# A change to a kernel

A Trainium2 kernel in raw Bass. Each change is traced through the code before it is run; then its result is given, and at the end why.

## The inputs

From the reference program:

~~~python
D_MODEL = 1024
BATCH = 1
SEQ = 256
DEPTH = 2
GRID_W = 64
CTX_LEN = 256
HEAD_DIM = 64
N_SLOTS = D_MODEL // HEAD_DIM
CONV_CH = D_MODEL // 2
CONV_W = 3
NA_HEADS = N_SLOTS // 2
NA_ROWS = 8
NA_COLS = 16
SWA_HEADS = N_SLOTS // 2
SWA_KV_HEADS = max(1, SWA_HEADS // 4)
SWA_WINDOW = 128
BLOCK = 128
DIFF_HEADS = N_SLOTS // 4
D_FF = 256 * math.ceil(8 * D_MODEL / 3 / 256)
N_EXPERTS = 8
TOP_K = 2
D_FF_EXPERT = D_FF // 2
ROPE_THETA = 10000.0
EPS = 1e-6
NEG = -1e30
N_EVEN = (DEPTH + 1) // 2
N_ODD = DEPTH // 2
NA_W = NA_HEADS * HEAD_DIM
EV_Q = 3 * CONV_CH + NA_W
EV_KV = 2 * NA_W
EV_OUT = CONV_CH + NA_W
C_Q = SWA_HEADS * HEAD_DIM
C_KV = SWA_KV_HEADS * HEAD_DIM
D_QK = DIFF_HEADS * 2 * HEAD_DIM
D_V = DIFF_HEADS * 2 * HEAD_DIM
OD_Q = C_Q + D_QK
OD_KV = 2 * C_KV + D_QK + D_V
OD_OUT = C_Q + D_V
DEPTH_2 = 1
A_HEAD_DIM = 64
A_HEADS_PER_GROUP = 4
A_GROUPS = ((128, 1), (512, 4), (2048, 16))
A_HEADS = A_HEADS_PER_GROUP * len(A_GROUPS)
B_HEADS = 8
B_NOPE = 64
def setup_inputs(seed=0):
    out = dict(first_inputs(seed))
    for name, value in second_inputs(seed + 1).items():
        if name != "x":
            out[name + "_2"] = value
    return out
def setup_inputs(seed=0):
    import zlib
    import numpy as np
    out = dict(_drawn_inputs(seed))
    spreads = {}
    factors = {'ev_q_g': 8.0,
     'ev_k_g': 8.0,
     'ev_rpb': 8.0,
     'od_cq_g': 8.0,
     'od_ck_g': 8.0,
     'od_sink': 8.0,
     'od_dq_g': 8.0,
     'od_dk_g': 5.448,
     'od_lam_q1': 3.032,
     'od_lam_k2': 5.406,
     'b_gate_2': 8.0,
     'mla_q_norm_2': 3.251,
     'od_subln_g': 3.112}
    for name, (base, spread) in spreads.items():
        noise = np.random.default_rng([zlib.crc32(name.encode()), seed]).standard_normal(out[name].shape)
        drawn = base * np.exp(spread * noise) if base else spread * noise
        out[name] = jnp.asarray(drawn.astype(out[name].dtype))
    for name, factor in factors.items():
        out[name] = (out[name] * factor).astype(out[name].dtype)
    return out
~~~

## The kernel

This version passes the check below. Parts that the changes do not touch are left out, as marked.

~~~python
import itertools
import math
from collections import Counter
from contextlib import ExitStack
import numpy as np
import concourse.bass as bass
from concourse import mybir
F32 = mybir.dt.float32
R32 = mybir.dt.float32r
U32 = mybir.dt.uint32
I32 = mybir.dt.int32
ALU = mybir.AluOpType
# ... lines 13 to 54 left out
def constants():
# ... lines 56 to 73 left out
    col = np.arange(64)
# ... lines 75 to 82 left out
    for dil in (1, 4, 16):
        masks.append((dist % dil == 0) & (dist // dil <= 64))
# ... lines 85 to 106 left out
JOINT = {
# ... lines 108 to 115 left out
    "ff_v": ("fth", "fhl", "rt", "tsq", "thl"), "ff_a": ("fsil", "fhh", "trl", "thh"),
# ... lines 117 to 126 left out
class Book:
    def __init__(self):
        self.at, self.now, self.sems, self.counting, self.by = {}, Counter(), {}, True, {}
    def did(self, name, *key, by=1):
        sem = SEM_OF.get(name, name)
        self.now[sem] += by
        if self.counting:
            assert (name, *key) not in self.at, (name, key)
            assert self.by.setdefault(sem, self.engine) == self.engine, (name, sem)
            self.at[name, *key] = sem, self.now[sem]
        assert self.at[name, *key] == (sem, self.now[sem]), (name, key)
# ... lines 138 to 155 left out
class Weight:
    def __init__(self, name, shape, at=None, turned=False):
        self.name, self.at, self.turned = name, [(0, n) for n in shape] if at is None else at, turned
    def __getitem__(self, idx):
        idx = idx if isinstance(idx, tuple) else (idx,)
        spans, out = list(self.at), []
        for span in spans:
            if isinstance(span, int):
                out.append(span)
# ... lines 165 to 167 left out
            if isinstance(want, int):
                out.append(a + want)
            else:
                lo, hi, _ = want.indices(b - a)
                out.append((a + lo, a + hi))
# ... lines 173 to 183 left out
        at = [p for p in self.at if not (isinstance(p, tuple) and isinstance(p[0], tuple))]
# ... lines 185 to 188 left out
class Packed:
    def __init__(self):
        self.start, self.size, self.blocks = {}, Counter(), {}
    def place(self, w):
        key = w.key()
        if key not in self.start:
# ... lines 195 to 200 left out
            self.blocks.setdefault(w.name, []).append(w)
# ... lines 202 to 215 left out
def _build(nc, ctx, I, cst_d, scr_d, out_d, packed):
# ... lines 217 to 219 left out
    FIRST, LAST = 16512, 229344
    def cols(name, col, n, dt=F32, parts=128):
        assert FIRST + 4 * (col + n) <= LAST, (name, col + n)
        return nc.alloc_sbuf_tensor_at(name, [parts, n], dt, offset=FIRST + 4 * col)[:, :]
    class Region:
# ... lines 225 to 228 left out
            x = cols(f"{self.name}{self.n}_", self.col, n, dt, parts)
            self.col += -(-n // 8) * 8
            return x
        def pair(self, n):
            return self(n, R32), self(n, R32)
        def some(self, count, n):
            return [self(n) for _ in range(count)]
    E0 = Region("keep", 0)
    cst = E0(NCORE)
    ident = cst[:, IDN:IDN + 128]
    H = E0(4 * D)
    h_t = [H[:, t * D:(t + 1) * D] for t in range(4)]
    VT, MODT = E0(256), E0(128)
    GMs, G16 = E0.some(2, 16), E0(128, F32, 16)
    STQ = E0(32, R32).rearrange("p (k v) -> p k v", v=4)
    GBC, SM = E0(2048), E0(384)
    EXPO = E0(8)
    SLOT0 = E0.col
    WORK = SLOT0 + 3 * 4096
    slot_raw, slot_lo, slot_hi, slot_sum = [], [], [], []
    def slot(col):
        s = len(slot_raw)
        slot_raw.append(cols(f"raw{s}_", col, 2048))
        slot_lo.append(cols(f"wlo{s}_", col, 2048, R32))
        slot_hi.append(cols(f"whi{s}_", col + 2048, 2048, R32))
        slot_sum.append(cols(f"wsum{s}_", col + 2048, 2048))
        return s
    for s in range(3):
        slot(SLOT0 + s * 4096)
    CB0 = (LAST - FIRST) // 4 - 2048
    CB = cols("silu_rows", CB0, 2048)
    PS = [ctx.enter_context(nc.psum_tensor(f"ps{i}", [128, 512], F32))[:, :] for i in range(8)]
    LA = Region("in", WORK)
    QT3, KT3 = v3(LA.pair(2048), 4), v3(LA.pair(2048), 4)
    V = LA(2048)
    V3 = V.rearrange("p (t f) -> p t f", t=4)
    XSa = LA.some(2, 1024)
    CV0 = LA.some(4, 512)
    BREV = LA.some(2, 2048)
    LB0 = LA.col
    AT4a = v3(LA.pair(4096), KT)
    TMa = LA.some(2, 512)
    GC, CUB = LA(1024), LA(516)
    GROW = [GC[:, 0:512], GC[:, 512:1024]]
    TMa.append(GROW[0])
    RP = CUB[:, 0:128]
    PTa = LA.some(2, 512)
    assert LA.col <= CB0
    XQ = [XSa[i // 2][:, (i % 2) * 512:(i % 2 + 1) * 512] for i in range(4)]
    slot_e = [slot(WORK + n) for n in (0, 4096, 14336, 18432, 22528)]
    YNT, Pa = QT3, XQ
    YNa = [BREV[0][:, t * 512:(t + 1) * 512] for t in range(2)]
    LB = Region("att", LB0)
    YC, TMPa = v3(LB.pair(2048), 4), LB.some(4, 512)
    LF = Region("ffn", WORK)
    AT4f = v3(LF.pair(4096), KT)
    LF0 = LF.col
# ... lines 286 to 296 stand in the diff
    TC, TS, LM, LP = A3(512), A3(512), A3(8), A3(128)
    CQ3, DQ3, DK3, CK3 = (v3(A3.pair(n), k) for n, k in ((1024, 4), (1024, 4), (2048, 4), (1024, 2)))
    CV = A3(512).rearrange("p (t f) -> p t f", t=4)
    DV = A3(2048).rearrange("p (t f) -> p t f", t=4)
    AT4o = v3(A3.pair(4096), KT)
    A30 = A3.col
    TMo = A3.some(3, 512)
    assert A3.col <= slot_f_end
    A3.col = A30
    XN, XR, XT, SQ = A3.some(2, 512), A3.some(4, 512), A3.some(2, 512), A3.some(2, 512)
    Po = A3.some(4, 512) + [h_t[t][:, o:o + 512] for t in (2, 3) for o in (0, 512)]
    PTo, YNo = A3.some(2, 512), A3.some(2, 512)
    M = Region("moe", WORK)
    XSP = [M.pair(1024) for _ in range(2)]
    GATE, SELM, RANK = M(16), M(16), M(16)
    LG, MX, IX, MD = M(16), M(16), M(16), M(16)
    IXu, FLG = M(16, U32), M(8, I32)
    SHR = M(16)
    MACC = M.some(2, 1024)
    M0 = M.col
    XSm = M.some(2, 1024)
    XT32 = M(2048).rearrange("p (k t) -> p k t", k=KT)
    M.col = M0
    PM = [v3(M(1024, R32), 8) for _ in range(2)]
    XG = v3(M.pair(1024), KT)
    TMG, SILm, HDm = M.some(2, 512), M.some(2, 512), M.some(2, 512)
    HT = v3(M.pair(1408), 11)
    PTm = [M(256, R32) for _ in range(2)]
    YP = M.pair(1024)
    slot_m = [slot(M.col + s * 4096) for s in range(3)]
    ROUTE = Region("route", CB0 + 2048 - 64 - NMOE)
    RW, CM = ROUTE(64).rearrange("p (k e) -> p k e", k=KT), ROUTE(NMOE)
    assert max(A3.col, M.col + 3 * 4096) <= CB0 + 2048 - 64 - NMOE
    TR = cols("piece", CB0 + 2048 - 64 - NMOE - 512, 512)
    assert M.col + 3 * 4096 <= CB0 + 2048 - 64 - NMOE - 512
    S = Region("mix", WORK)
    PG, BG = S(1024), GBC
    GA = S.some(2, 2048)
    QA, KA, VA = v3(S(1536), 6), v3(S(1536), 6), v3(S(1536), 2)
    QCT, KCT = v3(S.pair(1024), 4), v3(S.pair(512), 2)
    KPE = S(64)
    XRs, RTs, SQs = S.some(3, 512), S.some(2, 384), S.some(2, 512)
    slot_s = slot(S.col)
    S.col += 4096
    S0 = S.col
    AT2s = v3(S.pair(2048), KT)
    XSs, TMs = S.some(2, 1024), S.some(3, 512)
    S.col = S0
    OBT = v3(S.pair(1024), 4)
    S1 = S.col
    QM, KM = v3(S(2048), 8), v3(S(2048), 8)
    VM = VA.rearrange("p t f -> p (t f)")[:, 0:1024].rearrange("p (t f) -> p t f", t=2)
    QTMS = [QA.rearrange("p c t -> p (c t)")[:, t * 768:(t + 1) * 768] for t in range(2)]
    KTMS = [KA.rearrange("p c t -> p (c t)")[:, t * 768:(t + 1) * 768] for t in range(2)]
    YBs = [XRs[i] for i in range(2)]
    assert S.col <= S0 + 6144
    S.col = S0 + 6144
    OAT = v3(S.pair(512), 2)
    Ps, PTs, YA = S.some(4, 256), S.some(2, 256), S.some(2, 256)
    MSK2 = S(1536)
    S.col = S1
# ... lines 358 to 364 left out
    XSt, TMt = T.some(2, 1024), T.some(3, 512)
    T.col = T0
    HIDt = v3(T.pair(32 * 256), 32)
    RLt, YOt, JK = T.some(4, 512), T.some(2, 1024), T(512)
    slot_t = slot(T.col)
    class Tile:
        def __init__(self, src, k, n, slot, prev, gate):
            self.src, self.k, self.n, self.slot, self.prev, self.gate, self.done = src, k, n, slot, prev, gate, None
            self.sums = None
        def raw(self):
            return v3(slot_raw[self.slot][:, 0:self.k * self.n], self.k)
        def lo(self):
            return v3(slot_lo[self.slot][:, 0:self.k * self.n], self.k)
        def hi(self):
            return v3(slot_hi[self.slot][:, 0:self.k * self.n], self.k)
    TILES = []
    lent = {}
# ... lines 382 to 384 left out
    def empties(key, *events):
        if book.counting:
            emptied.setdefault(key, []).extend(events)
    xs_d = [I["x"][0, 0:128, :], I["x"][0, 128:256, :], I["ctx"][0, 0:128, :], I["ctx"][0, 128:256, :]]
    def col(name, k=0):
# ... lines 390 to 412 left out
    def row_free(p):
        return [("rt", ("o", 0), 1, 3)] if p == 5 else [("rt", ("ff2", 1), 1, 3)] if p in (10, 11) else []
# ... lines 415 to 417 left out
    NORM = {
# ... lines 419 to 423 left out
        "o": dict(after=("ff2", 1), free=[("prod", "ff2", 1, 1, 3)], xs_free=[("prod", "ff3", 1, 10, 0)], xs=XSo, tm=TMo, out=AT4o, tiles=4, mod=[
# ... lines 425 to 437 left out
    def normed_lo(N, p):
        return [("nlo", N, p, KT - 2)]
# ... lines 440 to 449 left out
    def ff_free(blk, k, back, name):
        i = blk * 11 + k - back
        return [(name, i // 11, i % 11)] if i >= 0 else []
# ... lines 453 to 461 left out
    def loaded():
        out, held = [], []
        for i, t in enumerate(TILES):
            held.append(i)
# ... lines 466 to 469 left out
    def next_tiles(at, *events):
# ... lines 471 to 473 left out
        while at["tile"] < len(TILES):
            i, t = at["tile"], TILES[at["tile"]]
            if t.gate != at["gate"] or t.slot not in at["slots"] or i >= n + at["ahead"] or (not t.sums and t.prev is not None and t.prev >= min(n - 1, busy)):
# ... lines 477 to 483 left out
    def again(e, at, taken, body):
        outer, before = at["due"], Counter(book.now)
        with e.If(taken == 1):
            at.update(due=outer.inner(), gate="again")
            body(1)
            at.update(due=outer, gate="")
# ... lines 490 to 497 left out
    def h_done(stage, t):
# ... lines 499 to 504 left out
        return [("res", stage, half, t) for half in range(2)]
# ... lines 506 to 542 left out
    def l0_units():
        out = []
        for t in range(4):
            for h in range(8):
# ... lines 547 to 561 left out
                out.append(Unit([(q, keys)], v, t, slice(h * 64, (h + 1) * 64), h == 0, h == 7, t * 8 + h, pre,
# ... lines 563 to 566 left out
    def l1_units():
        out = []
        kv = [(f, "ck", t) for t in range(4) for f in ("ohi", "olo")] + [("cv2", t) for t in range(4)]
        for t in range(2):
            for h in range(8):
# ... lines 572 to 578 left out
                out.append(Unit([(q, keys)], v, t, slice(h * 64, (h + 1) * 64), h == 0, h == 7, [t * 8 + h], pre,
                                sink=SNK[:, h:h + 1]))
        for t in range(2):
            for h in range(4):
                qk = []
                for i in range(2):
                    r = slice(i * 64, i * 64 + 64)
                    qk.append((sub(DQ3, r, h, slice(t * 128, (t + 1) * 128)),
# ... lines 587 to 591 left out
                out.append(Unit(qk, v, 2 + t, slice(h * 128, (h + 1) * 128), h == 0, h == 3, [n, n + 1], pre,
# ... lines 593 to 597 left out
    def dil_units():
# ... lines 599 to 601 left out
        for t in range(2):
            for h in range(12):
# ... lines 604 to 608 left out
                out.append(Unit([(q, keys)], v, (t, g // 2), slice(at, at + 64), h in (0, 8), h == 11, [t * 12 + h], pre))
        return out
    HEADS["a2"] = Heads(dil_units(), 3, Ps, PTs, {(t, 1): (YA[t], 2, OAT, t * 128) for t in range(2)})
    def mla_units():
# ... lines 613 to 615 left out
        for t in range(2):
            for h in range(8):
# ... lines 618 to 620 left out
                out.append(Unit([(q, keys)], v, t, slice(h * 64, (h + 1) * 64), h == 0, h == 7, [t * 8 + h], pre))
        return out
    HEADS["a3"] = Heads(mla_units(), 3, Ps, PTs, {t: (YBs[t], 4, OBT, t * 128) for t in range(2)})
    over = {
        "a0": dict(fresh=[("qhi", "k", 3), ("qlo", "k", 3)], masks=[], out_free=[]),
        "a1": dict(fresh=[("xn_v", "o", 2), ("xn_a", "o", 3), ("res", ("ff2", 1), 1, 3)], masks=[("l1",)], out_free=[]),
# ... lines 627 to 657 left out
    def tensor_program(e):
        due = Due(book)
        state = dict(tile=0, due=due, gate="", sums=iter(()), loads=None, adds=None)
        open_slots, turn_of = [0, 1, 2] + slot_e, Counter()
# ... lines 662 to 667 left out
        def use(src, k, n, gate=""):
            i = state["tile"]
            state["tile"] += 1
            if book.counting:
                s = min(state["loads"] or open_slots, key=lambda s: last_in.get(s, s - 100))
                packed.place(src)
                TILES.append(Tile(src, k, n, s, last_in.get(s), gate))
# ... lines 675 to 679 left out
        def sums(p, jj):
# ... lines 681 to 684 left out
            if book.counting:
                src = W["ada_w"][l, :, o:o + 256].t()
                packed.place(src)
                s = min(state["adds"] or open_slots, key=lambda s: last_in.get(s, s - 100))
                TILES.append(Tile(src, 2, 1024, s, last_in.get(s), ""))
# ... lines 690 to 739 left out
                    consumed(tile, "prod", *key, nt - 1)
            return bs
        def proj_by_token(key, x, nt, K, src, n, ready, ring):
            kc, tiles = 2048 // n, []
            for t in range(nt):
                b = take(ring, *key, t)
                for k in range(K):
                    if t == 0 and k % kc == 0:
                        tiles.append(use(src[k * 128:min(k + kc, K) * 128, :], min(kc, K - k), n))
# ... lines 749 to 756 left out
            consumed(tiles[-1][0], "prod", *key, nt - 1)
# ... lines 758 to 771 left out
            consumed(tile, "prod", *key, (m - 1) // per)
        def feat_halves(parts, x, m, ready, ring, between):
            held = []
            for half in range(2):
# ... lines 776 to 778 left out
                for n, (key, src, f0) in enumerate(parts):
                    if half == 0:
                        held.append((*use(src[:, f0 * 128:(f0 + m) * 128], KT, m * 128),
# ... lines 782 to 792 left out
                        consumed(tile, "prod", *key, m - 1)
# ... lines 794 to 808 left out
                                consumed(tile, "prod", "conv", *key)
# ... lines 810 to 849 left out
                                        consumed(tile, "prod", "od", kind, hf, p)
# ... lines 851 to 938 left out
                    y, nc_ = A.fin[g][:2]
                    b = take(A.ring, "fin", st, g)
                    for s, n in state["due"](("fy", st, g)):
                        e.wait_ge(s, n)
                    for c in range(nc_):
                        m = tr(b[:, c * 128:(c + 1) * 128], y[:, c * 128:(c + 1) * 128])
                    m.then_inc(*done("fin", st, g))
                if i in A.gates:
                    gate_rows(A.gates[i], A.ring)
        def head_turn(key, src, n, ready, ring="8"):
            b = take(ring, "ht", *key)
            for s, n_ in state["due"](*ready):
                e.wait_ge(s, n_)
            for c in range(n):
                m = tr(b[:, c * 128:(c + 1) * 128], src[:, c * 128:(c + 1) * 128])
            m.then_inc(*done("ht", *key))
        first = [(p, hf) for p in (0, 1) for hf in (0, 1)]
        for g, (p, hf) in enumerate(first):
            for kh in (0, 1):
                mod_product(p, hf, kh, "6")
            if g:
                mod_spread(*first[g - 1], "6")
        mod_spread(1, 1, "6")
        if book.counting:
            del open_slots[3:]
        for p in range(2):
            norm_turn("a", p)
        x4 = lambda A: (lambda k, t: sub(A, slice(None), k, slice(t * 128, (t + 1) * 128)))
        rdy = lambda N: (lambda t, k: normed(N, t // 2, k))
        w_ev = W["ev_w_in"][0]
        proj(("l0", "q"), x4(AT4a), 4, KT, w_ev[:, 1536:2048], 512, rdy("a"))
        proj(("l0", "v"), x4(AT4a), 4, KT, w_ev[:, 2560:3072], 512, rdy("a"))
        for t in range(4):
            head_turn(("q", t), XQ[t], 4, [("hn", "q", t)])
        state.update(sums=iter(SUMS[0:2]), loads=(0, 1), adds=(2,))
        proj(("l0", "k"), x4(AT4a), 4, KT, w_ev[:, 2048:2560], 512, rdy("a"))
        state["sums"] = iter(())
        for t in range(4):
            if t == 0:
                fill = convolved()
                advance(fill, 16)
            head_turn(("k", t), XQ[t], 4, [("hn", "k", t)], "o")
        advance(fill, HEADS["a0"].begun - 16)
        attend("a0", fill)
        state.update(loads=None, adds=None)
        y0 = lambda k, t: sub(YC, slice(None), k, slice(t * 128, (t + 1) * 128)) if k < 4 else \
            sub(YNT, slice(None), k - 4, slice(t * 128, (t + 1) * 128))
        r0 = lambda t, k: [("chi", k), ("clo", k)] if k < 4 else fin_done("a0", t)
        for half in range(2):
            (proj_by_token if half else proj)(("o", 0, half), y0, 4, KT, W["ev_w_out"][0][:, half * 512:half * 512 + 512],
                                              512, r0, "y" if half else "x")
        norm_turn("f", 0, "x")
        state["sums"] = iter(SUMS[12:])
        nf = lambda k: normed("f", 0, k) + normed("f", 1, k)
        for blk in range(2):
            bs = slice(blk * 1408, (blk + 1) * 1408)
            if blk == 0:
# ... lines 996 to 1003 stand in the diff
                feat(("ff3", blk, f0), AT4f, W["ffn_w3"][0][:, bs], f0, m, 512, nf, "7")
            if blk == 0:
                gate_rows(5)
            for half in range(2):
                by_token = blk and half
                (proj_by_token if by_token else proj)(
# ... lines 1010 to 1016 stand in the diff
        norm_turn("o", 1, "y")
        proj(("od", "ckv"), x4(AT4o), 4, KT, w_od[:, 1024:1280], 256, rdy("o"), "k")
        for t in range(2):
            head_turn(("cq", t), XR[t], 4, [("orot", "cq", t)], "h")
        fill = paired()
        advance(fill, HEADS["a1"].begun)
        for t in range(4):
            head_turn(("ck", t), XR[(2 + t) % 4][:, 128:384], 2, [("orot", "ck", t)], "x")
        attend("a1", fill)
        y1 = lambda k, t: sub(CQ3 if k < 4 else DQ3, slice(None), k % 4, slice(t * 128, (t + 1) * 128))
        for half in range(2):
            proj(("o", 1, half), y1, 2, KT, W["od_w_out"][0][:, half * 512:half * 512 + 512], 512,
                 lambda t, k: fin_done("a1", t if k < 4 else 2 + t), "6")
        for k0 in range(0, KT, 2):
            b = take("6", "mt", k0)
            for k in (k0, k0 + 1):
                for t in range(2):
                    for s, n in due(("mxn", t)):
                        e.wait_ge(s, n)
                    o = (k - k0) * 256 + t * 128
                    m = tr(b[:, o:o + 128], XSm[t][:, k * 128:(k + 1) * 128])
            m.then_inc(*done("mt", k0))
        bs = [take("6", "router", t) for t in range(2)]
        for k in range(KT):
            for t in range(2):
                for s, n in due(("mx_a" if k & 2 else "mx_v", k - k % 2), ("rw",)):
                    e.wait_ge(s, n)
                m = e.matmul(bs[t][:, 0:8], XT32[:, k, t * 128:(t + 1) * 128], RW[:, k, :], start=k == 0,
                             stop=k == KT - 1)
                if k == KT - 1:
                    m.then_inc(*done("router", t))
        b = take("6", "rank")
        for s, n in due(("sel",)):
            e.wait_ge(s, n)
        up, on = CM[:, UPPER:UPPER + 128], CM[:, ONES:ONES + 128]
        e.matmul(b[:, 0:8], up, SELM[:, 0:8], start=True, stop=True)
        e.matmul(b[:, 8:16], up, SELM[:, 8:16], start=True, stop=False)
        e.matmul(b[:, 8:16], on, SELM[:, 0:8], start=False, stop=True)
        e.matmul(b[:, 16:24], on, SELM[:, 0:8], start=True, stop=False)
        e.matmul(b[:, 16:24], on, SELM[:, 8:16], start=False, stop=True).then_inc(*done("rank"))
        def gather(r, ex):
            b = take("8", "gp", r, ex)
            for t in range(2):
                for s, n in state["due"](("hot", r, ex, t)):
                    e.wait_ge(s, n)
                m = tr(b[:, t * 128:(t + 1) * 128], PM[t][:, ex, :].bitcast(F32))
            m.then_inc(*done("gp", r, ex))
            for kb in range(2):
                b = take("8", "gx", r, ex, kb)
                for s, n in state["due"](*[(f, t) for f in ("mxh", "mxl") for t in range(2)]):
                    e.wait_ge(s, n)
                for j in range(4):
                    k = kb * 4 + j
                    for t in range(2):
                        for i in (1, 0):
                            m = e.matmul(b[:, j * 128:(j + 1) * 128], XSP[t][i][:, k * 128:(k + 1) * 128],
                                         PM[t][:, ex, :], start=t == 0 and i == 1, stop=t == 1 and i == 0)
                m.then_inc(*done("gx", r, ex, kb))
        def hidden(r, ex, c):
            f0, fw = CH[c]
            bs = {nm: take("8", "h" + nm, r, ex, c) for nm in ("1", "3")}
            for k0 in (0, 4):
                for nm in ("1", "3"):
                    if book.counting and (r, ex, c, k0, nm) == (0, 0, 0, 4, "3"):
                        open_slots.extend(slot_m)
                        lent.update({s: [("prod", "o", 1, 1, 1), ("res", ("o", 1), 1, 1)] for s in slot_m})
# ... lines 1083 to 1139 left out
        state["loads"] = (2, *slot_m)
        again(e, state, ask(e, state), experts)
        state["loads"] = None
        if book.counting:
            for s in slot_m:
                open_slots.remove(s)
        norm_turn("s", 0)
        w_in = W["w_in_2"]
        for n in range(6):
            if book.counting and n == 1:
                open_slots.append(slot_s)
                lent[slot_s] = [("scat", 1, 7, 1, 1)]
# ... lines 1152 to 1191 left out
        if book.counting:
            open_slots.remove(slot_s)
        norm_turn("t", 0)
        for f0 in range(0, 32, 2):
            if book.counting and f0 == 4:
                open_slots.append(slot_t)
                lent[slot_t] = [("prod", "mixo", 1, 1), ("post", "mix", 0, 1), ("post", "mix", 1, 1)]
# ... lines 1199 to 1224 left out
    def scalar_program(e):
        at = dict(tile=0, due=Due(book), gate="", ahead=2, slots={0, 1, 2, *slot_e})
        def due(*events):
            return at["due"](*events)
        def feed(*events):
            for i, t in next_tiles(at, *events):
                if t.sums:
                    continue
                for s, n in due((f"raw{t.slot}", i)):
# ... lines 1234 to 1347 left out
            norm_turned("a", p)
        def head_squares(w, t):
            feed(("prod", "l0", w, t))
            c = (4 if w == "k" else 0) + t
            for s, n in due(("prod", "l0", w, t), *([("hrd", *l0_head(c - 2))] if c > 1 else normed_lo("a", 1))):
                e.wait_ge(s, n)
            e.activation(TMa[c % 2], bank("l0", w, t), ACT.Square).then_inc(*did("hsq", w, t))
        def head_hi(w, t, dst):
            feed(("ht", w, t))
            high("qhi", (w, t), dst[0][:, :, t * 128:(t + 1) * 128], v3(XQ[t], 4), ("qsc", w, t))
        for t in range(4):
            head_squares("q", t)
        for t in range(4):
            feed(("prod", "l0", "v", t))
            if t % 2:
                for s, n in due(("prod", "l0", "v", t), ("nt", "a", 0, 6)):
                    e.wait_ge(s, n)
                e.activation(V3[:, t, :], bank("l0", "v", t), ACT.Copy).then_inc(*did("v_a", "l0", t))
                empties(("l0", "v", t), ("v_a", "l0", t))
        for t in range(4):
            head_hi("q", t, QT3)
        for s, n in due(("d_cb",)):
            e.wait_ge(s, n)
        e.activation(CB, CB, ACT.Silu).then_inc(*did("cb"))
        for t in range(4):
            head_squares("k", t)
        def convolved(i):
            for j in range(4):
                if i == CONV_AT["c", j] + 1:
                    feed(("prod", "conv", "c", j))
                    for s, n in due(("prod", "conv", "c", j), *([("cu", j - 2)] if j > 1 else [("spread", 1, 1)])):
                        e.wait_ge(s, n)
                    e.activation(GC[:, (j % 2) * 512:(j % 2 + 1) * 512], bank("conv", "c", j), ACT.Copy).then_inc(*did("cg", j))
                    empties(("conv", "c", j), ("cg", j))
                if i == CONV_AT["g", 3] + 1 + j:
                    feed(("prod", "conv", "g", 3))
                    high("chi", (j,), YC[0][:, j, :], CV0[j], ("cv", j), ("prod", "conv", "g", 3))
        at["ahead"] = 1
        convolved(-1)
        for t in range(4):
            at["ahead"] = 2 if t == 3 else 0
            head_hi("k", t, KT3)
        attend("a0", convolved)
        at["ahead"] = 2
        def norm_by_token(N, key):
            at["ahead"] = 1
            for t in range(4):
                feed(("prod", *key, 1, t))
                if t < 3:
                    norm_square(N, t)
                if t == 1:
                    norm_scale(N, 1)
            norm_turned(N, 0)
            at["ahead"] = 2
            norm_square(N, 3)
            norm_scale(N, 3)
            norm_turned(N, 1)
# ... lines 1405 to 1411 stand in the diff
                feed(("prod", "ff1", blk, f0, m - 1))
# ... lines 1413 to 1419 stand in the diff
                    empties(("ff1", blk, f0, j), ("fsil", blk, k))
                    high("fhh", (blk, k), HIDf[0][:, k, :], THDf[(blk * 11 + k) % 3], ("fth", blk, k),
                         *([("prod", "ff2", 0, 1, 3)] if blk else ()))
            for half in range(1 if blk else 2):
                for t in range(4):
                    feed(("prod", "ff2", blk, half, t))
        for s, n in due(("prod", "ff3", 1, 10, 0)):
            e.wait_ge(s, n)
        for i, nm in enumerate(("od_cq_g", "od_ck_g", "od_dq_g", "od_dk_g")):
            e.dma_start(GAIN[:, i * 64:(i + 1) * 64], I[nm].broadcast_to([128, 64])).then_inc(*did("l1", "g", i, by=16))
        for i, nm in enumerate(("od_lam_q1", "od_lam_k1", "od_lam_q2", "od_lam_k2")):
            e.dma_start(LV[:, i * 64:(i + 1) * 64], I[nm].broadcast_to([128, 64])).then_inc(*did("l1", "v", i, by=16))
        e.dma_start(SUBG, I["od_subln_g"].broadcast_to([128, 128])).then_inc(*did("l1", "sub", by=16))
        e.dma_start(SNK, I["od_sink"].broadcast_to([128, 8])).then_inc(*did("l1", "snk", by=16))
        e.dma_start(MSK, cst_d[:, SWAM:SWAM + 512]).then_inc(*did("l1", by=16))
        for s, n in due(("msum", 11, 3)):
            e.wait_ge(s, n)
        e.dma_start(CM, cst_d[:, NCORE:NCORE + NMOE]).then_inc(*did("rw", "cm", by=16))
        e.dma_start(RW, I["moe_router"][0].rearrange("(k p) e -> p k e", p=128)).then_inc(*did("rw", by=16))
        for s, n in due(("lam_s",)):
            e.wait_ge(s, n)
        e.activation(LM[:, 2:4], LM[:, 0:2], ACT.Exp).then_inc(*did("lam_e"))
        norm_by_token("o", ("ff2", 1))
        def odd_square(*key):
            w_ = 128 if key[0] == "ckv" else 512
            feed(("prod", "od", *key))
            c = ODD_UNITS.index(key)
            for s, n in due(("prod", "od", *key), *([("hrd", *ODD_UNITS[c - 2])] if c > 1 else normed_lo("o", 1))):
                e.wait_ge(s, n)
            e.activation(SQ[c % 2][:, 0:w_], bank("od", *key)[:, 0:w_], ACT.Square).then_inc(*did("hsq", *key))
        def odd_hi(kind, t, dst, n_):
            feed(("ht", kind, t))
            high("ohi", (kind, t), dst[0][:, 0:n_, t * 128:(t + 1) * 128], v3(bank("ht", kind, t)[:, 0:n_ * 128], n_),
                 ("ht", kind, t))
        def paired(i):
            for key in PAIRS:
                kind, hf, p = key
                if i == PAIR_AT[key] + 1 and kind != "dv":
                    odd_square(*key)
                if i == PAIR_AT[key] + 1 and kind == "dv" and p:
                    feed(("prod", "od", *key))
                    for s, n in due(("prod", "od", *key)):
                        e.wait_ge(s, n)
                    e.activation(DV[:, 2:4, hf * 256:hf * 256 + 256], v3(bank("od", *key), 2), ACT.Copy).then_inc(*did("dv_a", hf, p))
                    empties(("od", *key), ("dv_a", hf, p))
                if i == PAIR_AT[key] + 4 and kind != "dv":
                    feed(("ht", *key))
                    high("ohi", key, pair_out((DQ3 if kind == "dq" else DK3)[0], hf, p),
                         bank("ht", *key).rearrange("p (t c n) -> p t c n", t=2, c=2), ("ht", *key))
        for t in range(2):
            odd_square("cq", t)
        at["ahead"] = 1
        for t in range(4):
            feed(("prod", "od", "ckv", t))
        for t in range(2):
            odd_hi("cq", t, CQ3, 4)
        for t in range(4):
# ... lines 1477 to 1557 left out
        at["slots"].update(slot_m)
# ... lines 1559 to 1574 left out
        at["slots"].add(slot_s)
# ... lines 1576 to 1586 left out
        for n_ in range(6):
# ... lines 1588 to 1592 left out
            for t in range(2):
# ... lines 1594 to 1600 left out
                for s, n in due(("prod", "s", n_, t), *([("ht", "s", (c - 3) // 2, (c - 3) % 2)] if c > 2 else
                                                       normed_lo("s", 0))):
# ... lines 1603 to 1606 left out
        for g in range(2):
# ... lines 1608 to 1612 left out
            for t in range(2):
                w_ = 256 if g else 512
                for s, n in due(("prod", "lat", g, t), *([("lms", 0, t)] if g else normed_lo("s", 0))):
# ... lines 1616 to 1685 left out
        at["slots"].add(slot_t)
        for f0 in range(0, 32, 2):
            c = f0 // 2
            feed(("prod", "mlp1", f0, 0))
            for s, n in due(("prod", "mlp1", f0, 0), *([("tsq", f0 - 4)] if c > 1 else normed_lo("t", 0))):
# ... lines 1691 to 1701 left out
    def vector_program(e):
        at = dict(tile=0, due=Due(book), gate="", chain=0, ahead=2, sums=0, slots={0, 1, 2, *slot_e}, begun=None, owed=[])
        def due(*events):
            return at["due"](*events)
# ... lines 1706 to 1710 left out
        def feed(*events):
            n = max([place[event] for event in events], default=0)
            for i, t in next_tiles(at, *events):
                if t.sums:
                    at["owed"].append(i)
# ... lines 1716 to 1725 left out
        def add(n):
            i = at["owed"][0]
            if at["begun"] is None:
                at["begun"] = summed(i, TILES[i])
            for _ in range(n):
                if next(at["begun"], None) is None:
                    at["begun"] = None
                    at["owed"].pop(0)
                    return
# ... lines 1735 to 1737 left out
        def summed(i, t):
            p, jj = t.sums
            gate, nv = MODS[p][3], vectors_of(p)
            for s, n in due((f"raw{t.slot}", i), ("cb",), *gm_free(p)):
                e.wait_ge(s, n)
            for c in range(2):
                for v in range(nv):
                    k = 2 * jj + c
                    x = GM_OF[p][:, v * 8 + k:v * 8 + k + 1] if gate else MODT_OF[p][:, 2 * k + v:2 * k + v + 1]
                    junk = slot_sum[t.slot][:, (c * nv + v) % 2 * 1024:(c * nv + v) % 2 * 1024 + 1024]
                    m = e.scalar_tensor_tensor(out=junk, in0=slot_raw[t.slot][:, c * 1024:c * 1024 + 1024], scalar=1.0,
# ... lines 1749 to 2052 left out
        if at["owed"]:
            add(9)
        l0_norms("k")
        CU3 = CUB.rearrange("p (s t) -> p s t", s=2)
        two = lambda x: x.rearrange("p (s t) -> p s t", s=2)
        def convolved(i):
            for j in range(4):
                g, cv = GC[:, (j % 2) * 512:(j % 2 + 1) * 512], CV0[j]
                if i == CONV_AT["u", j] + 1:
                    taps = [VT[:, VROW["ev_conv_w"] + 4 * m + j:VROW["ev_conv_w"] + 4 * m + j + 1] for m in range(3)]
                    feed(("prod", "conv", "u", j))
                    for s, n in due(("cg", j), ("prod", "conv", "u", j), ("z_cu",), *([("cw", j - 1)] if j else [])):
                        e.wait_ge(s, n)
                    e.tensor_tensor(CU3[:, :, 1:257], two(g), two(bank("conv", "u", j)), ALU.mult).then_inc(*did("cu", j))
                    empties(("conv", "u", j), ("cu", j))
                    for s, n in due(("cu", j), ("hrd", "k", 3)):
                        e.wait_ge(s, n)
                    e.tensor_scalar(two(cv), CU3[:, :, 0:256], taps[0], None, ALU.mult).then_inc(*link())
                    for s, n in linked():
                        e.wait_ge(s, n)
                    e.scalar_tensor_tensor(out=two(cv), in0=CU3[:, :, 1:257], scalar=taps[1], in1=two(cv), op0=ALU.mult,
                                           op1=ALU.add).then_inc(*link())
                    for s, n in linked():
                        e.wait_ge(s, n)
                    e.scalar_tensor_tensor(out=two(cv), in0=CU3[:, :, 2:258], scalar=taps[2], in1=two(cv), op0=ALU.mult,
                                           op1=ALU.add).then_inc(*did("cw", j))
                if i == CONV_AT["g", j] + 1:
                    feed(("prod", "conv", "g", j))
                    for s, n in due(("cw", j), ("prod", "conv", "g", j)):
                        e.wait_ge(s, n)
                    e.tensor_tensor(cv, cv, bank("conv", "g", j), ALU.mult).then_inc(*did("cv", j))
                    empties(("conv", "g", j), ("cv", j))
                if i == CONV_AT["g", 3] + 2 + j:
                    feed(("prod", "conv", "g", 3))
                    low("clo", (j,), YC[1][:, j, :], cv, YC[0][:, j, :], ("chi", j))
        at["ahead"] = 1
        convolved(-1)
        for t in range(4):
            at["ahead"] = 2 if t == 3 else 0
            l0_turned("k", t, KT3)
        attend("a0", convolved)
        at.update(sums=4, ahead=2)
        for half in range(2):
            if half:
                for v in range(2):
                    gain("n2a", sc2, v, 3, 4)
                at["ahead"] = 1
            for t in range(4):
                feed(("prod", "o", 0, half, t))
                c = half * 4 + t
                gated(("o", 0), half, t, bank("o", 0, half, t),
                      GBC[:, (t // 2) * D + half * 512:(t // 2) * D + half * 512 + 512], TMPa[c % 4],
                      ("prod", "o", 0, half, t), *spr(2), *([("res", ("o", 0), 0, t)] if half else []))
                empties(("o", 0, half, t), ("rt", ("o", 0), half, t))
                if half and t < 3:
                    norm_scale("f", t)
        norm_turned("f", 0)
# ... lines 2110 to 2116 stand in the diff
            cosv = cst[:, ROPC:ROPC + 64].rearrange("p (i q f) -> p i q f", i=2, q=2)
            sinv = cst[:, ROPS:ROPS + 64].rearrange("p (i q f) -> p i q f", i=2, q=2)
            GN = GAIN.rearrange("p (g q h f) -> p g q h f", g=4, q=2, h=2)
            for s, n in due(("l1",), ("cst",), ("prod", "ff3", 1, 10, 0)):
                e.wait_ge(s, n)
            for g in range(4):
                sc = 0.125 if g in (0, 2) else 1.0
                for i in range(2):
                    for hh in range(2):
                        e.scalar_tensor_tensor(out=TC5[:, g, i, :, hh, :], in0=cosv[:, i], scalar=sc, in1=GN[:, g, :, hh, :],
                                               op0=ALU.mult, op1=ALU.mult)
                        m = e.scalar_tensor_tensor(out=TS5[:, g, i, :, hh, :], in0=sinv[:, i], scalar=-sc if hh == 0 else sc,
                                                   in1=GN[:, g, :, 1 - hh, :], op0=ALU.mult, op1=ALU.mult)
            m.then_inc(*did("tab"))
            e.tensor_tensor(LP[:, 0:64], LV[:, 0:64], LV[:, 64:128], ALU.mult)
            e.tensor_tensor(LP[:, 64:128], LV[:, 128:192], LV[:, 192:256], ALU.mult).then_inc(*link())
            for s, n in linked():
                e.wait_ge(s, n)
            e.tensor_reduce(LM[:, 0:2], LP.rearrange("p (a b) -> p a b", a=2), AX.X, ALU.add).then_inc(*did("lam_s"))
        for blk in range(2):
            for f0 in range(0, 11, 2):
                m = min(2, 11 - f0)
                feed(("prod", "ff1", blk, f0, m - 1))
                feed(("prod", "ff3", blk, f0, m - 1))
# ... lines 2141 to 2147 stand in the diff
                    empties(("ff3", blk, f0, j), ("fth", blk, k))
                    low("fhl", (blk, k), HIDf[1][:, k, :], th, HIDf[0][:, k, :], ("fhh", blk, k))
            if blk == 0:
                gate_rows(5)
            for half in range(2):
                if blk and half:
                    for v in range(2):
                        gain("n1b", sc1b, v, 6, 7)
                    tables()
                    at["ahead"] = 1
                for t in range(4):
                    feed(("prod", "ff2", blk, half, t))
                    before = [("res", ("ff2", blk), 0, t)] if half else [("res", ("ff2", 0), 1, t)] if blk else []
                    gated(("ff2", blk), half, t, bank("ff2", blk, half, t),
                          GBC[:, (t // 2) * D + half * 512:(t // 2) * D + half * 512 + 512], TMPf[t],
                          ("prod", "ff2", blk, half, t), *spr(5), *before)
                    empties(("ff2", blk, half, t), ("rt", ("ff2", blk), half, t))
                    if blk and half and t < 3:
                        norm_scale("o", t)
        norm_turned("o", 0)
        at["ahead"] = 2
        norm_scale("o", 3)
        norm_turned("o", 1)
        for s, n in due(("lam_e",)):
            e.wait_ge(s, n)
        e.tensor_tensor(LM[:, 4:5], LM[:, 2:3], LM[:, 3:4], ALU.subtract).then_inc(*link())
        for s, n in linked():
            e.wait_ge(s, n)
        e.tensor_scalar(LM[:, 4:5], LM[:, 4:5], LAM_INIT, None, ALU.add)
        e.tensor_scalar(SUBG, SUBG, 1.0 - LAM_INIT, None, ALU.mult).then_inc(*did("lam_u"))
        def odd_unit(*key):
            w_, c = 128 if key[0] == "ckv" else 512, ODD_UNITS.index(key)
            return w_, w_ // 64, c, [x[c % len(x)][:, 0:w_] for x in (XN, XR, XT)]
        def odd_means(*key):
            w_, nh, c, _ = odd_unit(*key)
            head_means(key, nh, 64, SQ[c % 2], SSN[c % 8])
        def odd_scale(*key):
            w_, nh, c, (xn, _, _) = odd_unit(*key)
            past = [("orot", *turned_kind(*ODD_UNITS[c - 2]))] if c > 1 else [*normed_lo("o", 1)]
            head_scale(key, bank("od", *key)[:, 0:w_], nh, 64, SSN[c % 8], xn, ("prod", "od", *key), *past)
            if key[0] != "ckv":
                empties(("od", *key), ("hn", *key))
        def odd_rotate(*key):
            w_, nh, c, (xn, xr, xt) = odd_unit(*key)
            g = dict(cq=0, ckv=1, dq=2, dk=3)[key[0]]
            heads = lambda x: x.rearrange("p (h f) -> p h f", f=64)
            wide = lambda x, n: x.rearrange("p (o f) -> p o f", o=1).broadcast_to([128, n, 64])
            past = [("ht", *turned_kind(*ODD_UNITS[c - 4]))] if c > 3 else []
            for s, n in due(("hn", *key), ("tab",), *past):
                e.wait_ge(s, n)
            if ("orp", *key) in rotated:
                pair = range(2) if len(key) == 3 else (key[1],)
                for o, t in enumerate(pair):
                    x = slice(o * w_ // len(pair), (o + 1) * w_ // len(pair))
                    m = e.tensor_tensor(heads(xr[:, x]), heads(xn[:, x]),
                                        wide(TC[:, (g * 2 + t) * 64:(g * 2 + t) * 64 + 64], nh // len(pair)), ALU.mult)
                m.then_inc(*link())
# ... lines 2205 to 2401 left out
        def scattered(r, ex):
            for t in range(2):
                for half in range(2):
# ... lines 2405 to 2409 left out
                    if r and (ex, t, half) > (0, 0, 0):
                        n = ex * 4 + t * 2 + half - 1
                        past.append(("acc", 1, n // 4, n // 2 % 2, n % 2))
# ... lines 2413 to 2454 left out
        at["slots"].update(slot_m)
# ... lines 2456 to 2464 left out
        at["slots"].add(slot_s)
# ... lines 2466 to 2623 left out
        at["slots"].add(slot_t)
        for f0 in range(0, 32, 2):
# ... lines 2626 to 2637 left out
    def gpsimd_program(e):
        at = dict(due=Due(book))
        due = at["due"]
# ... lines 2641 to 2665 left out
        def residual(stage, half, t, tmp):
            dst = h_t[t][:, half * 512:half * 512 + 512]
            for s, n in due(("rt", stage, half, t), *([("res", ("ff2", 0), half, t)] if stage == ("ff2", 1) else [])):
                e.wait_ge(s, n)
            e.tensor_tensor(dst, dst, tmp, ALU.add).then_inc(*did("res", stage, half, t))
# ... lines 2671 to 2699 left out
        for blk in range(2):
            if blk == 0:
                gate_rows(5)
            for half in range(2):
                for t in range(4):
                    residual(("ff2", blk), half, t, TMPf[t])
# ... lines 2706 to 2755 left out
    def sync_program(e):
        at = dict(tile=0, due=Due(book), gate="")
        order = loaded()
        def load_tiles(upto):
            while at["tile"] < upto and TILES[order[at["tile"]]].gate == at["gate"]:
                i = order[at["tile"]]
                t = TILES[i]
                for s, n in at["due"](*([TILES[t.prev].done] if t.prev is not None else lent.get(t.slot, []))):
# ... lines 2764 to 2766 left out
                e.dma_start(slot_raw[t.slot][:, 0:w_], src).then_inc(*did(f"raw{t.slot}", i, by=16))
                at["tile"] += 1
        load_tiles(place["prod", "l0", "q", 0] + 1)
# ... lines 2770 to 2839 left out
~~~

## The check

Each version is built for the chip and then run in the instruction-level simulator with its race detector on. The run must end, and the outputs must be finite and agree with the reference within bounds. A version can fail by a data race, a semaphore race, a deadlock, NaN or inf, wrong values, a read of memory that it has not written, or a refusal by the build. The simulator fills memory that was never written with NaN and refuses most reads of bytes that still belong to an earlier tile.

## Change 1, to the kernel above

~~~diff
--- before.py
+++ after.py
@@ -286,11 +286,12 @@
     XSf, TMf = LF.some(4, 1024), LF.some(3, 512)
     LF.col = LF0
     HIDf = v3(LF.pair(11 * 512), 11)
+    slot_f, slot_g = slot(LF.col), slot(LF.col + 4096)
+    LF.col += 8192
+    slot_f_end = LF.col
     SILf, THDf = LF.some(3, 512), LF.some(3, 512)
-    slot_f = slot(LF.col)
-    LF.col += 4096
-    slot_f_end = LF.col
-    TMPf = LF.some(4, 512)
+    TMPf = SILf + THDf[0:1]
+    assert LF.col <= CB0
     XSo = Region("odx", WORK + 4096).some(4, 1024)
     A3 = Region("odd", WORK)
     MSK, GAIN, LV, SNK, SUBG = A3(512), A3(256), A3(256), A3(8), A3(128)
@@ -996,8 +997,9 @@
                 feat_halves([(("ff1", 0, 0), W["ffn_w1"][0][:, bs], 0), (("ff3", 0, 0), W["ffn_w3"][0][:, bs], 0)], AT4f, 2,
                             lambda half, k: normed("f", half, k), "7", lambda: norm_turn("f", 1, "y"))
                 if book.counting:
-                    open_slots.append(slot_f)
-                    lent[slot_f] = [("prod", "o", 0, 1, 3), ("res", ("o", 0), 1, 3)]
+                    open_slots.extend((slot_f, slot_g))
+                    lent.update({s: [("prod", "o", 0, 1, 3), ("res", ("o", 0), 1, 3)] for s in (slot_f, slot_g)})
+                    state.update(loads=(0, 1, slot_f), adds=(2, slot_g))
             for f0 in range(0 if blk else 2, 11, 2):
                 m = min(2, 11 - f0)
                 feat(("ff1", blk, f0), AT4f, W["ffn_w1"][0][:, bs], f0, m, 512, nf, "7")
@@ -1010,7 +1012,8 @@
                     ("ff2", blk, half), x4(HIDf), 4, 11, W["ffn_w2"][0][bs, half * 512:half * 512 + 512], 512,
                     lambda t, k: [("fhh", blk, k), ("fhl", blk, k)], "y" if by_token else "7")
         if book.counting:
-            open_slots.remove(slot_f)
+            del open_slots[3:]
+        state.update(loads=None, adds=None)
         norm_turn("o", 0, "x")
         w_od = W["od_w_in"][0]
         proj(("od", "cq"), x4(AT4o), 2, KT, w_od[:, 0:512], 512, rdy("o"), "h")
@@ -1405,7 +1408,7 @@
         for t in range(4):
             feed(("prod", "o", 0, 0, t))
         norm_by_token("f", ("o", 0))
-        at["slots"].add(slot_f)
+        at["slots"].update((slot_f, slot_g))
         for blk in range(2):
             for f0 in range(0, 11, 2):
                 m = min(2, 11 - f0)
@@ -1413,7 +1416,8 @@
                 feed(("prod", "ff3", blk, f0, m - 1))
                 for j in range(m):
                     k = f0 + j
-                    for s, n in due(("prod", "ff1", blk, f0, j), *(ff_free(blk, k, 3, "fth")), *normed_lo("f", 1)):
+                    for s, n in due(("prod", "ff1", blk, f0, j), *(ff_free(blk, k, 3, "fth")), *normed_lo("f", 1),
+                                    *([("res", ("ff2", 0), 1, 3)] if blk else [])):
                         e.wait_ge(s, n)
                     e.activation(SILf[(blk * 11 + k) % 3], bank("ff1", blk, f0, j),
                                  ACT.Silu).then_inc(*did("fsil", blk, k))
@@ -2110,7 +2114,7 @@
         at["ahead"] = 2
         norm_scale("f", 3)
         norm_turned("f", 1)
-        at["slots"].add(slot_f)
+        at["slots"].update((slot_f, slot_g))
         def tables():
             six = lambda x: x.rearrange("p (g i q h f) -> p g i q h f", g=4, i=2, q=2, h=2)
             TC5, TS5 = six(TC), six(TS)
@@ -2141,7 +2145,8 @@
                 for j in range(m):
                     k = f0 + j
                     th = THDf[(blk * 11 + k) % 3]
-                    for s, n in due(("fsil", blk, k), ("prod", "ff3", blk, f0, j), *(ff_free(blk, k, 3, "fhl"))):
+                    for s, n in due(("fsil", blk, k), ("prod", "ff3", blk, f0, j), *(ff_free(blk, k, 3, "fhl")),
+                                    *([("res", ("ff2", 0), 1, 3)] if blk else [])):
                         e.wait_ge(s, n)
                     e.tensor_tensor(th, SILf[(blk * 11 + k) % 3], bank("ff3", blk, f0, j),
                                     ALU.mult).then_inc(*did("fth", blk, k))
~~~

### Trace

1. The hunks, in order.
- Layout: `slot_f, slot_g` now sit directly after `HIDf`. `SILf`/`THDf` follow them. `TMPf = SILf + THDf[0:1]` replaces four own buffers. There is a new `assert LF.col <= CB0`.
- Tensor, block 0: both slots are opened and lent, with `loads=(0, 1, slot_f)` and `adds=(2, slot_g)`.
- Tensor, end: `del open_slots[3:]`, and both lists go back to None.
- Scalar: both slots are admitted; the Silu loop waits on `("res", ("ff2", 0), 1, 3)` in block 1.
- Vector: both slots are admitted; the `fth` multiply gets the same block 1 wait.

2. Layout, in 4-byte columns from `WORK`.
- `AT4f` is 0–8192 and `HIDf` 8192–19456.
- `slot_f` is 19456–23552 and `slot_g` 23552–27648; `slot_f_end` is 27648.
- `SILf` is 27648–29184 and `THDf` 29184–30720.
- `TMPf[0..2]` is therefore 27648–29184, and `TMPf[3]` is 29184–29696.

3. Does the new assert hold? It needs WORK + 30720 <= CB0, and NCORE is in a left-out line. The unchanged assert on `A3.col` supplies a bound.
- A3: 1160 (masks and gains) + 1160 (`TC, TS, LM, LP`) = 2320.
- Plus 2048+2048+4096+2048 = 12560, plus 512+2048 = 15120, plus `AT4o` 8192 = 23312.
- Plus `XN, XR, XT, SQ` 5120 = 28432, `Po` 2048 = 30480, `PTo, YNo` 2048 = 32528.
- WORK + 32528 <= CB0 + 1984 - NMOE gives WORK + 30544 + NMOE <= CB0.
- `CM[:, UPPER:UPPER + 128]` and `CM[:, ONES:ONES + 128]`, two different 128-column matrices, make NMOE at least 256, and 176 suffices.

The assert holds. The other one, `A3.col <= slot_f_end`, compares 23312+1536 = 24848 with 27648, which also holds.

4. Who used the new slot columns before? In LA, `AT4a` is 18432–26624, `TMa` 26624–27648, `GC` 27648–28672, `CUB` 28672–29192 and `PTa` 29192–30216. In LB, `YC` is 18432–22528 and `TMPa` 22528–24576. `slot_g` thus covers `TMPa`'s tail and `TMa`, which the old slot did not reach. The first load into either slot waits for `("prod", "o", 0, 1, 3)` and `("res", ("o", 0), 1, 3)`. The product ends the reads of `YC`. The last residual on GpSimd ends the reads of `TMPa`. `TMa` belongs to norm a and the head squares, which attention and that product follow. Both slots are in `lent`, so a first tile that is a sum waits too.

5. Do the first `SILf`/`THDf` writes meet old readers? `SILf` covers `GC` and `CUB`. Scalar writes only after `normed_lo("f", 1)`, a late Vector event that follows Vector's `cu` and `cw` work on those bytes. `GROW` also lies in `GC`; could `gate_rows(5)` use it? The helper is left out. However, `cg` waits for `("spread", 1, 1)` before overwriting `GC`, which points to `GROW` serving `mod_spread`. Gate rows also run inside attention, beside the convolution's use of `GC`. Nothing printed shows a conflict. `THDf` covers `PTa`; Vector's write waits for `("prod", "ff3", 0, f0, j)`, and TensorE's matmuls complete in program order by the Trainium skill's TensorE page, so its attention reads are past.

6. Block 0, the alias.
- k=0: Scalar writes `SILf[0]`, Vector `THDf[0]`; then `fhh` and `fhl` read it.
- k=3 reuses both after `fth` 0 and `fhl` 0.
- k=10 uses index 1.

Gated t=0..3 then writes `SILf[0..2]` and `THDf[0]`. It waits for `prod ff2 0 0 t`, whose matmuls waited for `fhh`/`fhl` of every k. `fhh` of 0, 3, 6, 9 has therefore finished reading `THDf[0]`. Vector itself read `SILf`, and each `fhl` those matmuls waited for follows that `fth`. Half 1 carries `("res", ("ff2", 0), 0, t)`. Closed.

7. Block 1, the alias. Index (11+k)%3 gives 2, 0, 1 for k=0, 1, 2, and 0 at k=10. Before k=0, GpSimd may still be reading `TMPf`. The added wait for `("res", ("ff2", 0), 1, 3)` covers Scalar's Silu and Vector's multiply, and that is the last residual of block 0. Could an earlier residual still be reading? Per the Trainium skill's GPSIMD page, completion needs all eight cores, and each core starts the next instruction only after its own share, so the last event covers the earlier ones. Gated in block 1 waits for `prod ff2 1 half t`, after all `fhh 1`; k=1, 4, 7, 10 in `THDf[0]` are read. Half 1 waits for residual half 0.

8. Can the new waits form a cycle? Residual (0, 1, 3) needs `rt`, which needs `prod ff2 0 1 3`. Before reaching the wait, Scalar has run all of block 0 and `feed(("prod", "ff2", 0, half, t))` for both halves, so every tile that product needs has been split by Scalar. Vector reaches its wait after its own gated writes. GpSimd's loop needs only `rt`. No edge returns.

9. Are three load slots enough? An ff2 half has 11 k-blocks at four per tile: 3 tiles of 4, 4, 3. `proj_by_token` of ff2 (1,1) holds all three at once, in 0, 1 and `slot_f`. ff1/ff3 tiles are 8×256 = 2048, one each. The count fits exactly and overlap shrinks. Sums alternate between 2 and `slot_g`; the earlier phase ran `adds=(2,)` with one slot. How `loaded` and `next_tiles` order the sums is left out in part, so a stall there is possible but nothing printed shows one.

10. What does norm o overwrite? `AT4o` is 15120–23312, and `TMo` 23312–24848 reaches `slot_g`. The norm-o transposes that feed the turned output follow ff2 (1,1) on the tensor queue, and `free` names `("prod", "ff2", 1, 1, 3)`, so weight reads are over. Sum tiles are covered through Vector: it reads them before its `fhl` for block 1, k=10, which the ff2 (1,1) matmuls waited for. Scalar's `due(("msum", 11, 3))` also precedes `norm_by_token("o", ...)`. `TMPf` starts at 27648, past `TMo`. `SQ` (27408–28432) overlaps `TMPf[0..1]`; its first write waits for `normed_lo("o", 1)`, which follows those residuals. `Po` (28432–30480) overlaps `TMPf[1..3]`, and `fresh` for a1 holds the res of (ff2, 1), 1, 3. After `del open_slots[3:]` no od weight lands in these slots.

11. Forecast: no fault follows from the printed lines. The riskiest access is Scalar's first block 1 Silu into `SILf`, now also `TMPf`, closed by `*([("res", ("ff2", 0), 1, 3)] if blk else [])`. The remaining doubt is a deadlock in the sum-tile order, or a hidden user of `GC`. The version should pass.

Verdict before the run: it passes the check (chance of passing: 82 in 100).

### Result

The version passed the check.

## Why change 1 passed

A near version failed with a data race:

~~~text
RaceCondition: Single-core race (core 0)
WRITE(odd21__169) without proper synchronization with prior op READ(ffn15__134) which is Pool instruction #62, but this WRITE is only synchronized with Pool instructions through #61.
Prior Instruction I-20152 :  PL TensorTensor wait:S[s_res]>=16 out=[dt.float32@keep2__50_set+3584:[[4096, 128], [1, 512]]] in=[dt.float32@keep2__50_set+3584:[[4096, 128], [1, 512]], dt.float32@ffn15__134_set:[[512, 128], [1, 512]]] op=AluOpType.add  update:S[s_res]++1
[cut]
~~~

From that version to this one:

~~~diff
--- before.py
+++ after.py
@@ -287,11 +287,9 @@
     LF.col = LF0
     HIDf = v3(LF.pair(11 * 512), 11)
+    slot_f, slot_g = slot(LF.col), slot(LF.col + 4096)
+    LF.col += 8192
+    slot_f_end = LF.col
     SILf, THDf = LF.some(3, 512), LF.some(3, 512)
-    slot_f = slot(LF.col)
-    LF.col += 4096
-    slot_f_end = LF.col
     TMPf = SILf + THDf[0:1]
-    slot_g = slot(LF.col)
-    LF.col += 4096
     assert LF.col <= CB0
     XSo = Region("odx", WORK + 4096).some(4, 1024)
~~~

The place most easily broken is the alias `TMPf = SILf + THDf[0:1]` meeting layer 1's buffers. In columns from `WORK`, `AT4o` is 15120–23312, its low half 19216–23312. `slot_f, slot_g = slot(LF.col), slot(LF.col + 4096)` now stands before `SILf, THDf`, so the four `TMPf` pieces lie at 27648–29696, past `AT4o` and past `TMo`, which ends at 24848.

In the near version `SILf` and `THDf` came first. `TMPf[3]`, which is `THDf[0]`, lay at 20992–21504, inside the low half of `AT4o`. The message fits: `keep2` is `H`, so regions number from 1; `odd21` is then the low half of `AT4o` and `ffn15` is `THDf[0]`. The offset 3584 is tile 3, half 1, and the wait for 16 matches the residual of `("ff2", 1)`, 1, 3. Vector runs `norm_turned("o", 0)` before `norm_scale("o", 3)`, so the writer is likely a low-half write for tiles 0 and 1; the printed norm entry's `free` names only `("prod", "ff2", 1, 1, 3)`, not that residual.

The rule, from the message: a write needs an order after the last Pool read. Here no bytes are shared. Later overlaps, `SQ` and `Po`, wait for `normed_lo("o", 1)` and `("res", ("ff2", 1), 1, 3)`.

On a chip. No chip run of this version is shown, and a pass in the simulator leaves that open.

The trace in hindsight. The forecast was right. Step 10 decided it, with "`TMPf` starts at 27648, past `TMo`", though step 11 ranked the first block 1 Silu above that placement.

Step 4: "`TMPa`'s tail and `TMa`, which the old slot did not reach": the old `slot_f`, 22528–26624, covered all of `TMPa`; only `TMa` was beyond it.

Step 5: "`SILf` covers `GC` and `CUB`": `CUB` holds 28672–29188, so its last four columns lie in `THDf[0]`.

Step 8: "GpSimd's loop needs only `rt`": block 1 also waits for `("res", ("ff2", 0), half, t)`, and `gate_rows(5)` runs first.

Step 9: "8×256 = 2048, one each": at `f0` 10, `m` is 1, giving 1024.

Steps 5 and 9 rested on left-out lines (`gate_rows`, `loaded`); the run settles both doubts in the simulator.

To carry over. When scratch buffers are merged or reordered in a hand-placed region, recompute their columns against the next phase's buffers, and check that each overlapping write waits for the last read of that scratch.
